# A change to a kernel

A Trainium2 kernel in Tile for eight cores. Each change is traced through the code before it is run; then its result is given, and at the end why.

## The inputs

From the reference program:

~~~python
D_MODEL = 1024
BATCH = 1
SEQ = 512
DEPTH = 1
ATTN_HEADS = 8
ATTN_KV_HEADS = 2
ATTN_GROUP = ATTN_HEADS // ATTN_KV_HEADS
HEAD_DIM = 64
WINDOW = 128
BLOCK = 128
NUM_BUCKETS = 32
MAX_DISTANCE = 128
GLA_HEADS = 4
GLA_KEY_DIM = D_MODEL // 2
GLA_VAL_DIM = D_MODEL
GLA_HEAD_K = GLA_KEY_DIM // GLA_HEADS
GLA_HEAD_V = GLA_VAL_DIM // GLA_HEADS
GLA_GATE_RANK = 16
GLA_GATE_TAU = 16.0
GLA_CHUNK = 64
D_FF = -(-8 * D_MODEL // (3 * 256)) * 256
PLE_DIM = 256
EPS = 1e-6
SPLITS = (ATTN_HEADS * HEAD_DIM, ATTN_KV_HEADS * HEAD_DIM, ATTN_KV_HEADS * HEAD_DIM,
          GLA_KEY_DIM, GLA_KEY_DIM, GLA_VAL_DIM, GLA_GATE_RANK, GLA_VAL_DIM,
          D_MODEL, D_MODEL)
D_IN = (ATTN_HEADS * HEAD_DIM + 2 * ATTN_KV_HEADS * HEAD_DIM + 2 * GLA_KEY_DIM
        + 2 * GLA_VAL_DIM + GLA_GATE_RANK + 2 * D_MODEL)
kernel_name = "hybrid_swa_gla_gated_merge"
_first_inputs = setup_float32
_narrow_inputs = setup_float32
~~~

The reference program's inputs, by name, type and shape, before any split over the cores:

~~~text
x: bfloat16 [1, 512, 1024]
p: bfloat16 [1, 1, 512, 256]
w_in: bfloat16 [1, 1024, 5904]
w_gk2: bfloat16 [1, 16, 512]
b_gk: bfloat16 [1, 512]
sinks: bfloat16 [1, 8]
rel_table: bfloat16 [32, 8]
w_proj_attn: bfloat16 [1, 512, 1024]
w_proj_gla: bfloat16 [1, 1024, 1024]
gla_norm: bfloat16 [1, 256]
w_out: bfloat16 [1, 1024, 1024]
norm_mix: bfloat16 [1, 1024]
norm_ffn: bfloat16 [1, 1024]
w_ffn_in: bfloat16 [1, 1024, 5632]
w_ffn_out: bfloat16 [1, 2816, 1024]
norm_ple: bfloat16 [1, 1024]
w_ple_gate: bfloat16 [1, 1024, 1024]
w_ple: bfloat16 [1, 256, 1024]
norm_final: bfloat16 [1024]
~~~

## The kernel

This version passes the check below.

~~~python
import contextlib
import math
import numpy as np
import ml_dtypes
import concourse.bass as bass
from concourse import mybir
from concourse.libnrt import ArmIdentity, logical_to_physical_core_id
from concourse.kernels.custom_comms.operand import get_peer_info
BF = mybir.dt.bfloat16
F32 = mybir.dt.float32
U16 = mybir.dt.uint16
ACT = mybir.ActivationFunctionType
ALU = mybir.AluOpType
POOL = mybir.EngineType.Pool
GROUPS = [list(range(8))]
ALL = ("core_a", "core_b", "hbm")
TG = ("core_a", "core_b")
LN_EXP = "natural_log_exp_and_others"
EXP_TANH = "exp_and_others"
SILU_TANH = "silu_and_others"
D = 1024
S = 512
EPS = 1e-6
ZMIN = -160.0
FF = 1408
EXT = 384
WINDOW = 4
def input_shard_spec():
    return {
        "p": (None, None, TG, None),
        "w_gk2": (None, None, TG),
        "b_gk": (None, TG),
        "sinks": (None, ALL),
        "rel_table": (None, ALL),
        "w_proj_attn": (None, None, "hbm"),
        "w_proj_gla": (None, None, "hbm"),
        "w_out": (None, "hbm", None),
        "w_ffn_out": (None, "hbm", None),
        "w_ple_gate": (None, None, "hbm"),
        "w_ple": (None, None, "hbm"),
        "norm_final": ("hbm",),
    }
def _bucket(dist):
    if dist < 16:
        return dist
    large = 16 + int(np.float32(np.log(np.float32(dist / 16.0))) / np.float32(math.log(8.0)) * np.float32(16))
    return min(large, 31)
def _onehot():
    t = np.zeros((33, EXT), dtype=np.float32)
    for m in range(EXT):
        dist = 255 - m
        if 0 <= dist < 128:
            t[_bucket(dist), m] = -1.0
        else:
            t[32, m] = 1e30
    return t.astype(ml_dtypes.bfloat16)
def kernel(tc, ins, outs):
    nc = tc.nc
    V, A, PE, G, SP = nc.vector, nc.scalar, nc.tensor, nc.gpsimd, nc.sync
    out = outs[0]
    c_onehot = nc.inline_tensor(_onehot(), name="c_onehot")
    with contextlib.ExitStack() as stk:
        sb = stk.enter_context(tc.sbuf_pool(name="sb", bufs=1))
        rot = stk.enter_context(tc.sbuf_pool(name="rot", bufs=2))
        dr = stk.enter_context(tc.tile_pool(name="dr", bufs=1, space=bass.MemoryType.DRAM))
        pp = stk.enter_context(tc.psum_pool(name="pp", bufs=1))
        stk.enter_context(tc.manual_schedule())
        def T(shape, dt, name):
            return sb.tile(shape, dt, name=name)
        BANKS = {"mm": 4, "acc": 2, "tr": 2}
        def bank(tag="mm", dt=F32, name=None):
            return pp.tile([128, 512 if dt == F32 else 1024], dt, tag=tag, bufs=BANKS[tag], name=name or tag)
        early_cm = tc.sbuf_pool(name="early", bufs=1)
        early = early_cm.__enter__()
        def E(shape, dt, name):
            return early.tile(shape, dt, name=name)
        loads = []
        def wload(dst, src):
            d = SP.dma_start(out=dst, in_=src)
            if len(loads) >= WINDOW:
                tc.add_manual_dep(
                    d.ins, loads[-WINDOW].ins.name,
                    mybir.DependencyInfo(mybir.DependencyClass.Sync, mybir.DependencyReason.DATA), reason="load window",
                )
            loads.append(d)
        def rsqrt(dst, src, scale=1.0):
            A.activation(dst, src, ACT.Ln, bias=epst[:], scale=scale)
            A.activation(dst, dst, ACT.Exp, scale=-0.5)
        x_sb = E([128, 4, D], BF, "x_sb")
        xr = ins["x"][0].rearrange("(t p) d -> p t d", p=128)
        vecA = E([9, 128], BF, "vecA")
        tab = E([32, 1], BF, "tab")
        onehot = E([33, EXT], BF, "onehot")
        w_gk = E([128, 8, 16], BF, "w_gk")
        w_gk2 = E([16, 128], BF, "w_gk2")
        win = ins["w_in"][0].rearrange("(k p) n -> p k n", p=128)
        A.dma_start(out=vecA[0:8, :], in_=ins["norm_mix"][0].rearrange("(k p) -> k p", p=128))
        for t in range(4):
            SP.dma_start(out=x_sb[:, t, :], in_=xr[:, t, :])
        A.preload_act_table_set(LN_EXP)
        zero = T([128, 512], BF, "zero")
        V.memset(zero[:], 0.0)
        epst = T([128, 1], F32, "epst")
        V.memset(epst[:], EPS)
        lnhalf = T([128, 1], F32, "lnhalf")
        V.memset(lnhalf[:], math.log(0.5))
        ident = T([128, 128], BF, "ident")
        G.memset(ident[:], 0.0)
        G.affine_select(out=ident[:], in_=ident[:], compare_op=ALU.not_equal, fill=1.0, base=0, pattern=[[-1, 128]], channel_multiplier=1)
        tabx = E([33, 128], BF, "tabx")
        G.dma_start(out=tab[:], in_=ins["rel_table"][:, :])
        G.dma_start(out=onehot[:], in_=c_onehot[:])
        G.dma_start(out=w_gk2[:], in_=ins["w_gk2"][0])
        G.dma_start(out=vecA[8:9, :], in_=ins["b_gk"][:, :])
        G.memset(tabx[32:33, :], 1.0)
        mask = E([128, 512], BF, "mask")
        dT = E([128, 512], BF, "dT")
        G.memset(dT[:], 0.0)
        G.memset(mask[:], 1.0)
        G.affine_select(out=mask[:], in_=mask[:], compare_op=ALU.is_ge, fill=0.0, base=0, pattern=[[0, 4], [1, 128]], channel_multiplier=-1)
        G.tensor_copy(tabx[0:32, :], tab[:].to_broadcast([32, 128]))
        def warmup(n):
            ps = bank("mm", name="warm")
            for _ in range(n):
                PE.matmul(ps[:], lhsT=zero[:, 0:128], rhs=zero[:], start=True, stop=True)
        SP.dma_start(out=w_gk[:], in_=win[:, :, 2816:2832])
        pid = SP.partition_id()
        hh = SP.snap(pid // 2)
        par = SP.snap(pid % 2)
        kvh = SP.snap(pid // 4)
        def wcols(dst, start, n):
            wload(dst, win[:, :, bass.ds(start, n)])
        w_qk = E([128, 8, 128], BF, "w_qk")
        w_kg = E([128, 8, 128], BF, "w_kg")
        w_qg = E([128, 8, 128], BF, "w_qg")
        w_tm = E([128, 8, 320], BF, "w_tm")
        wcols(w_kg[:], 1280 + hh * 128, 128)
        wcols(w_qg[:], 768 + hh * 128, 128)
        wcols(w_qk[:, :, 0:64], pid * 64, 64)
        wcols(w_qk[:, :, 64:128], 512 + kvh * 64, 64)
        wcols(w_tm[:, :, 0:128], 1792 + pid * 128, 128)
        wcols(w_tm[:, :, 128:192], 640 + kvh * 64, 64)
        wcols(w_tm[:, :, 192:320], 2832 + pid * 128, 128)
        sink_b = E([128, 1], BF, "sink_b")
        SP.dma_start(out=sink_b[:], in_=ins["sinks"][0].partition_broadcast(128))
        vecB = E([18, 128], BF, "vecB")
        SP.dma_start(out=vecB[0:8, :], in_=ins["norm_ffn"][0].rearrange("(k p) -> k p", p=128))
        SP.dma_start(out=vecB[8:16, :], in_=ins["norm_ple"][0].rearrange("(k p) -> k p", p=128))
        SP.dma_start(out=vecB[16:18, :], in_=ins["gla_norm"][0].rearrange("(k p) -> k p", p=128))
        w_ga = T([128, 8, 512], BF, "w_ga")
        w_gg = T([128, 8, 512], BF, "w_gg")
        w_pa = T([128, 4, 512], BF, "w_pa")
        w_pg = T([128, 8, 512], BF, "w_pg")
        p_sb = E([128, 256], BF, "p_sb")
        w_pl = E([128, 2, 512], BF, "w_pl")
        w_o = T([128, 4, D], BF, "w_o")
        w1 = T([128, 8, 2 * FF], BF, "w1")
        nf = T([128, 512], BF, "nf")
        for h in range(4):
            wload(w_ga[:, 2 * h : 2 * h + 2, :], win[:, 2 * h : 2 * h + 2, bass.ds(3856 + par * 512, 512)])
        for h in range(4):
            wload(w_gg[:, 2 * h : 2 * h + 2, :], win[:, 2 * h : 2 * h + 2, bass.ds(4880 + par * 512, 512)])
        wpa_r = ins["w_proj_attn"][0].rearrange("(r p) n -> p r n", p=128)
        for h in range(2):
            wload(w_pa[:, 2 * h : 2 * h + 2, :], wpa_r[:, 2 * h : 2 * h + 2, :])
        wload(p_sb[:], ins["p"][0, 0])
        wload(w_pl[:], ins["w_ple"][0].rearrange("(k p) n -> p k n", p=128))
        wpg_r = ins["w_proj_gla"][0].rearrange("(r p) n -> p r n", p=128)
        for h in range(4):
            wload(w_pg[:, 2 * h : 2 * h + 2, :], wpg_r[:, 2 * h : 2 * h + 2, :])
        wo_r = ins["w_out"][0].rearrange("(k p) n -> p k n", p=128)
        for h in range(4):
            wload(w_o[:, h : h + 1, :], wo_r[:, h : h + 1, :])
        w1r = ins["w_ffn_in"][0].rearrange("(k p) n -> p k n", p=128)
        CH = [(0, 512), (512, 512), (1024, 384)]
        for off, n in CH:
            for base in (0, FF):
                for h in range(4):
                    ks = slice(2 * h, 2 * h + 2)
                    wload(w1[:, ks, base + off : base + off + n], w1r[:, ks, bass.ds(par * FF + 2 * base + off, n)])
        send_a = T([128, 8, 64], BF, "send_a")
        recv_a = T([128, 8, 64], BF, "recv_a")
        send_g = T([128, 8, 65], F32, "send_g")
        recv_g = T([128, 8, 65], F32, "recv_g")
        warmup(4)
        psx = [[bank("tr", BF), bank("tr", BF)], [bank("acc", BF), bank("acc", BF)]]
        def xT(t):
            for k in range(8):
                o = (k % 4) * 256 + (t % 2) * 128
                PE.transpose(psx[t // 2][k // 4][:, o : o + 128], x_sb[:, t, k * 128 : k * 128 + 128], ident[:])
        hT = E([128, 8, S], BF, "hT")
        vecTA = E([128, 8], F32, "vecTA")
        bgk = E([128, 1], F32, "bgk")
        def xev(tp, then=None):
            for k in range(4):
                if k == 1 and then:
                    then()
                for eng, kk in ((V, k), (A, k + 4)):
                    src = psx[tp][kk // 4][:, k * 256 : k * 256 + 256]
                    dst = hT[:, kk, tp * 256 : tp * 256 + 256]
                    if eng is V:
                        V.tensor_scalar(dst, src, vecTA[:, kk : kk + 1], None, ALU.mult)
                    else:
                        A.activation(dst, src, ACT.Copy, scale=vecTA[:, kk : kk + 1])
        ssq = E([128, 4], F32, "ssq")
        rsx = E([128, 4], F32, "rsx")
        rsh = E([128, 4], F32, "rsh")
        hilo = E([128, 4, 2], BF, "hilo")
        def ssq_act(t):
            junk = rot.tile([128, D], BF, tag="junk", bufs=1, name="junk")
            A.activation(junk[:], x_sb[:, t, :], ACT.Square, scale=1.0 / 32.0, accum_out=ssq[:, t : t + 1])
        def ssq_dve(t):
            junk = rot.tile([128, D], BF, tag="junkv", bufs=1, name="junkv")
            V.tensor_tensor_reduce(
                out=junk[:], in0=x_sb[:, t, :], in1=x_sb[:, t, :], scale=1.0 / D, scalar=0.0,
                op0=ALU.mult, op1=ALU.add, accum_out=ssq[:, t : t + 1],
            )
        psv = bank("mm", BF)
        PE.transpose(psv[:, 0:8], vecA[0:8, :], ident[0:8, 0:8])
        V.tensor_copy(vecTA[:], psv[:, 0:8])
        xT(0)
        ssq_act(0)
        xT(1)
        ssq_dve(1)
        ssq_act(2)
        xev(0)
        xT(2)
        xT(3)
        pse = bank("mm")
        PE.matmul(pse[:, 0:EXT], lhsT=tabx[:], rhs=onehot[:], start=True, stop=True)
        ssq_dve(3)
        A.activation(rsx[:], ssq[:], ACT.Ln, bias=epst[:])
        xev(1, lambda: A.activation(rsx[:], rsx[:], ACT.Exp, scale=-0.5))
        psk = bank("mm")
        pskg = bank("mm")
        def half(tp, w, ps):
            for k in range(8):
                c = slice(tp * 256, tp * 256 + 256)
                PE.matmul(ps[:, c], lhsT=w[:, k, :], rhs=hT[:, k, c], start=k == 0, stop=k == 7)
        half(0, w_gk, psk[0:16, :])
        half(0, w_kg, pskg)
        V.tensor_copy(hilo[:, :, 0], rsx[:])
        V.tensor_tensor(hilo[:, :, 1], rsx[:], hilo[:, :, 0], ALU.subtract)
        V.tensor_scalar(rsh[:], rsx[:], 0.5, None, ALU.mult)
        half(1, w_gk, psk[0:16, :])
        gkT = E([16, S], BF, "gkT")
        V.tensor_copy(gkT[:], psk[0:16, :])
        psr = bank("mm")
        for t in range(4):
            for i in range(2):
                PE.matmul(psr[:, t * 128 : t * 128 + 128], lhsT=hilo[:, t, i : i + 1].to_broadcast([128, 128]), rhs=ident[:], start=i == 0, stop=i == 1)
        def projT(w, ks, ps):
            for k in ks:
                PE.matmul(ps[:], lhsT=w[:, k, :], rhs=hT[:, k, :], start=k == 0, stop=k == 7)
        psz = bank("mm")
        PE.matmul(psz[:], lhsT=w_gk2[:], rhs=gkT[:], start=True, stop=True)
        psb = bank("tr", BF)
        PE.transpose(psb[:, 0:9], vecA[:], ident[0:9, 0:9])
        half(1, w_kg, pskg)
        rsB = E([128, S], F32, "rsB")
        A.activation(rsB[:], psr[:], ACT.Copy)
        gpid = G.partition_id()
        ghh = G.snap(gpid // 2)
        hT_own = E([128, 8, 128], BF, "hT_own")
        G.tensor_copy(hT_own[:], hT[:, :, bass.ds(ghh * 128, 128)])
        rso_h = T([128, 1], F32, "rso_h")
        G.tensor_copy(rso_h[:], rsh[:, bass.ds(ghh, 1)])
        sink = E([128, 1], F32, "sink")
        nsink = E([128, 1], F32, "nsink")
        G.tensor_copy(sink[:], sink_b[:])
        G.tensor_scalar(nsink[:], sink[:], -1.0, None, ALU.mult)
        V.tensor_copy(bgk[:], psb[:, 8:9])
        zc = rot.tile([128, S], F32, tag="dd", bufs=7, name="zc")
        V.tensor_tensor(zc[:], psz[:], rsB[:], ALU.mult)
        az = E([128, S], F32, "az")
        A.activation(az[:], zc[:], ACT.Abs, bias=bgk[:])
        A.activation(az[:], az[:], ACT.Exp, scale=-1.0)
        A.activation(az[:], az[:], ACT.Ln, bias=1.0)
        A.preload_act_table_set(EXP_TANH)
        zd = E([128, S], F32, "zd")
        kgT = E([128, S], BF, "kgT")
        qgT = E([128, S], BF, "qgT")
        qaT = E([64, S], BF, "qaT")
        kaT = E([64, S], BF, "kaT")
        gc = E([128, S], F32, "gc")
        V.tensor_scalar(zd[:], zc[:], bgk[:], ZMIN, ALU.add, ALU.max)
        V.tensor_tensor(kgT[:], pskg[:], rsB[:], ALU.mult)
        ext = E([128, EXT], BF, "ext")
        V.tensor_copy(ext[:], pse[:, 0:EXT])
        V.tensor_scalar(zd[:], zd[:], 0.0, None, ALU.min)
        V.tensor_tensor_scan(gc[:], zd[:], az[:], 0.0, ALU.add, ALU.subtract)
        scr = dr.tile([128 * EXT], BF, name="scr")
        G.dma_start(out=scr[:].rearrange("(p n) -> p n", p=128), in_=ext[:])
        nbias = E([128, 256], BF, "nbias")
        sap = scr[:]
        G.dma_start(out=nbias[:], in_=bass.AP(tensor=sap.tensor, offset=sap.offset + 127, ap=[[EXT - 1, 128], [1, 256]]))
        psqg = bank("mm")
        projT(w_qg, range(8), psqg)
        psq = bank("mm")
        projT(w_qk, range(8), psq)
        def gdiff(h, eng):
            nb = S // (2 * h)
            gv = gc[:].rearrange("p (b two h) -> p b two h", two=2, h=h)
            dd = rot.tile([128, S], F32, tag="dd", bufs=7, name="dd")
            dv = dd[:].rearrange("p (b two h) -> p b two h", two=2, h=h)
            ref = gv[:, :, 0, h - 1 : h].to_broadcast([128, nb, h])
            eng.tensor_tensor(dv[:, :, 0, :], ref, gv[:, :, 0, :], ALU.subtract)
            eng.tensor_tensor(dv[:, :, 1, :], gv[:, :, 1, :], ref, ALU.subtract)
            return dd
        def gexp(dd, h, scale=1.0 / 16.0):
            ee = rot.tile([128, S], BF, tag="ee", bufs=3, name="ee")
            A.activation(ee[:], dd[:], ACT.Exp, scale=scale)
            return ee
        def gmul(ee, h):
            f = E([128, S], BF, f"f{h}")
            fv = f[:].rearrange("p (b two h) -> p b two h", two=2, h=h)
            ev = ee[:].rearrange("p (b two h) -> p b two h", two=2, h=h)
            kv = kgT[:].rearrange("p (b two h) -> p b two h", two=2, h=h)
            qv = qgT[:].rearrange("p (b two h) -> p b two h", two=2, h=h)
            V.tensor_tensor(fv[:, :, 0, :], ev[:, :, 0, :], kv[:, :, 0, :], ALU.mult)
            V.tensor_tensor(fv[:, :, 1, :], ev[:, :, 1, :], qv[:, :, 1, :], ALU.mult)
            return f
        gv16 = gc[:].rearrange("p (b h) -> p b h", h=16)
        dd0 = rot.tile([128, S], F32, tag="dd", bufs=7, name="dd0")
        V.tensor_tensor(dd0[:].rearrange("p (b h) -> p b h", h=16), gv16, gv16[:, :, 7:8].to_broadcast([128, 32, 16]), ALU.subtract)
        dd256 = gdiff(256, G)
        dd128 = gdiff(128, G)
        dd64 = gdiff(64, G)
        dd32 = gdiff(32, G)
        dd16 = gdiff(16, V)
        V.scalar_tensor_tensor(qgT[:], psqg[:], 128.0 ** -0.5, rsB[:], ALU.mult, ALU.mult)
        fq = E([128, S], BF, "fq")
        fk = E([128, S], BF, "fk")
        A.activation(fq[:], dd0[:], ACT.Exp, scale=1.0 / 16.0)
        A.activation(fk[:], dd0[:], ACT.Exp, scale=-1.0 / 16.0)
        ns = E([128, 4, 256], F32, "ns")
        nm = E([128, 4], F32, "nm")
        rsum = E([128, 4], F32, "rsum")
        es = E([128, 4], F32, "es")
        rden = E([128, 4], F32, "rden")
        pr = E([128, 4, 256], BF, "pr")
        prT = E([128, 8, 128], BF, "prT")
        va = E([128, 4, 192], BF, "va")
        so = E([128, 4, 128], F32, "so")
        def tm(t):
            ps = bank("acc" if t < 2 else "tr")
            for k in range(8):
                PE.matmul(ps[:, 0:192], lhsT=hT[:, k, t * 128 : t * 128 + 128], rhs=w_tm[:, k, 0:192], start=k == 0, stop=k == 7)
            A.activation(va[:, t, :], ps[:, 0:192], ACT.Copy, scale=rsx[:, t : t + 1])
        pss = [None] * 4
        def score(n):
            lo = 128 if n == 0 else 0
            pss[n] = pss[n - 2][:, 256:512] if n > 1 else bank("acc")
            PE.matmul(pss[n][:, lo:256], lhsT=qaT[:, n * 128 : n * 128 + 128], rhs=kaT[:, (n - 1) * 128 + lo : (n + 1) * 128], start=True, stop=True)
        def soft(n):
            lo = 128 if n == 0 else 0
            V.tensor_tensor_reduce(
                out=ns[:, n, lo:256], in0=pss[n][:, lo:256], in1=nbias[:, lo:256], scale=1.0, scalar=nsink[:],
                op0=ALU.add, op1=ALU.min, accum_out=nm[:, n : n + 1],
            )
            A.activation(pr[:, n, lo:256], ns[:, n, lo:256], ACT.Exp, bias=nm[:, n : n + 1], scale=-1.0, accum_out=rsum[:, n : n + 1])
        ee16 = gexp(dd16, 16)
        V.tensor_tensor(fk[:], fk[:], kgT[:], ALU.mult)
        V.tensor_tensor(fq[:], fq[:], qgT[:], ALU.mult)
        f16 = gmul(ee16, 16)
        ee256 = gexp(dd256, 256)
        f256 = gmul(ee256, 256)
        ee128 = gexp(dd128, 128)
        tm(0)
        f128 = gmul(ee128, 128)
        tm(1)
        V.scalar_tensor_tensor(qaT[:], psq[0:64, :], -0.125, rsB[0:64, :], ALU.mult, ALU.mult)
        V.tensor_tensor(kaT[:], psq[64:128, :], rsB[64:128, :], ALU.mult)
        ee64 = gexp(dd64, 64)
        f64 = gmul(ee64, 64)
        tm(2)
        ee32 = gexp(dd32, 32)
        f32_ = gmul(ee32, 32)
        tm(3)
        for n in range(4):
            score(n)
        soft(0)
        soft(1)
        sga = T([128, 512], BF, "sga")
        sgg = T([128, 512], BF, "sgg")
        def gate(w, s):
            ps = bank("mm")
            for k in range(8):
                PE.matmul(ps[:], lhsT=hT_own[:, k, :], rhs=w[:, k, :], start=k == 0, stop=k == 7)
            A.activation(s[:], ps[:], ACT.Tanh, scale=rso_h[:])
        col = stk.enter_context(contextlib.ExitStack())
        cc = col.enter_context(tc.collective(replica_groups=GROUPS, shared_outs=[recv_a[:], recv_g[:]], sems=2, stream="ea"))
        sem_a, sem_g = cc.sems
        aT = E([128, 4, 4, 128], BF, "aT")
        psd = bank("mm", name="psd")
        for j in range(4):
            b = 128 * j
            PE.matmul(psd[:, b : b + 128], lhsT=fk[:, b : b + 128], rhs=fq[:, b : b + 128], start=True, stop=True)
            for c in range(4):
                o = 32 * c
                PE.matmul(psd[o : o + 16, b + o + 16 : b + o + 32], lhsT=f16[:, b + o : b + o + 16], rhs=f16[:, b + o + 16 : b + o + 32], start=True, stop=True)
            for c in range(2):
                o = 64 * c
                PE.matmul(psd[o : o + 32, b + o + 32 : b + o + 64], lhsT=f32_[:, b + o : b + o + 32], rhs=f32_[:, b + o + 32 : b + o + 64], start=True, stop=True)
            PE.matmul(psd[0:64, b + 64 : b + 128], lhsT=f64[:, b : b + 64], rhs=f64[:, b + 64 : b + 128], start=True, stop=True)
        ps1 = bank("mm", name="ps1")
        for b in range(2):
            PE.matmul(ps1[:, b * 128 : b * 128 + 128], lhsT=f128[:, 256 * b : 256 * b + 128], rhs=f128[:, 256 * b + 128 : 256 * b + 256], start=True, stop=True)
        ps2 = bank("mm", name="ps2")
        for j in range(2):
            PE.matmul(ps2[:, j * 256 : j * 256 + 256], lhsT=f256[:, j * 128 : j * 128 + 128], rhs=f256[:, 256:512], start=True, stop=True)
        V.copy_predicated(dT[:], mask[:].bitcast(U16), psd[:])
        A.activation(aT[:].rearrange("p j i n -> p (j i) n")[:, 1:12:10, :], ps1[:, 0:256].rearrange("p (a n) -> p a n", a=2), ACT.Copy)
        A.activation(aT[:, 0:2, 2:4, :], ps2[:].rearrange("p (j i t) -> p j i t", j=2, i=2), ACT.Copy)
        soft(2)
        soft(3)
        def og(half):
            ps = bank("mm")
            for t in (2 * half, 2 * half + 1):
                o = (t % 2) * 128
                for k in range(8):
                    PE.matmul(ps[:, o : o + 128], lhsT=hT[:, k, t * 128 : t * 128 + 128], rhs=w_tm[:, k, 192:320], start=k == 0, stop=k == 7)
            e = rot.tile([128, 2, 128], F32, tag="oge", name="oge")
            for t in (2 * half, 2 * half + 1):
                A.activation(e[:, t % 2, :], ps[:, (t % 2) * 128 : (t % 2) * 128 + 128], ACT.Tanh, scale=rsh[:, t : t + 1])
            hs = slice(2 * half, 2 * half + 2)
            V.scalar_tensor_tensor(so[:, hs, :], e[:], 1.0, ps[:, 0:256].rearrange("p (i n) -> p i n", i=2), ALU.add, ALU.mult)
        sgd = send_g[:, :, 0:64].bitcast(BF).rearrange("p (t w) n -> p t w n", w=2)
        sgw = send_g[:].rearrange("p (t w) n -> p t w n", w=2)
        def glao(half):
            ps = bank("acc")
            for i in (2 * half, 2 * half + 1):
                c = slice((i % 2) * 128, (i % 2) * 128 + 128)
                for j in range(i + 1):
                    lhs = dT[:, i * 128 : i * 128 + 128] if j == i else aT[:, j, i, :]
                    PE.matmul(ps[:, c], lhsT=lhs, rhs=va[:, j, 0:128], start=j == 0, stop=j == i)
            hs = slice(2 * half, 2 * half + 2)
            for i in (2 * half, 2 * half + 1):
                c = slice((i % 2) * 128, (i % 2) * 128 + 128)
                V.scalar_tensor_tensor(sgd[:, i, 0, :], ps[:, c], rsx[:, i : i + 1], so[:, i, :], ALU.mult, ALU.mult)
            for i in (2 * half, 2 * half + 1):
                c = slice((i % 2) * 128, (i % 2) * 128 + 128)
                junk = rot.tile([128, 128], BF, tag="junk2", name="junk2")
                A.activation(junk[:], ps[:, c], ACT.Square, scale=1.0 / 16.0, accum_out=send_g[:, 2 * i, 64:65])
            (G if half == 0 else V).tensor_copy(sgw[:, hs, 1, :], sgw[:, hs, 0, :])
        og(0)
        V.tensor_scalar(es[:], nm[:], sink[:], None, ALU.add)
        A.activation(es[:], es[:], ACT.Exp)
        og(1)
        glao(0)
        glao(1)
        inc_g = cc.remote_dma_broadcast_einops(recv_g[:], send_g[:], remote_sem=sem_g, rearrange="R P S F -> S P R F")
        V.tensor_tensor(es[:], es[:], rsum[:], ALU.add)
        V.reciprocal(rden[:], es[:])
        pst = bank("tr", BF)
        for n in range(4):
            for j in range(2):
                if n == 0 and j == 0:
                    continue
                PE.transpose(pst[:, (2 * n + j) * 128 : (2 * n + j + 1) * 128], pr[:, n, j * 128 : j * 128 + 128], ident[:])
        V.tensor_copy(prT[:, 1:8, :], pst[:, 128:1024].rearrange("p (a b) -> p a b", b=128))
        psB = bank("acc", BF)
        PE.transpose(psB[:, 0:18], vecB[:], ident[0:18, 0:18])
        pso = bank("mm")
        for n in range(4):
            for i in range(1 if n == 0 else 0, 2):
                PE.matmul(pso[:, n * 64 : n * 64 + 64], lhsT=prT[:, 2 * n + i, :], rhs=va[:, n - 1 + i, 128:192], start=(i == 0 or n == 0), stop=i == 1)
        sav = send_a[:].rearrange("p (t w) n -> p t w n", w=2)
        for w in range(2):
            V.tensor_tensor(
                sav[:, :, w, :], pso[:, 0:256].rearrange("p (t n) -> p t n", t=4),
                rden[:].unsqueeze(2).to_broadcast([128, 4, 64]), ALU.mult,
            )
        inc_a = cc.remote_dma_broadcast_einops(recv_a[:], send_a[:], remote_sem=sem_a, rearrange="R P S F -> S P R F")
        vecTB = T([128, 18], F32, "vecTB")
        V.tensor_copy(vecTB[:, 0:16], psB[:, 0:16])
        V.tensor_scalar(vecTB[:, 16:18], psB[:, 16:18], 0.5, None, ALU.mult)
        gate(w_ga, sga)
        gate(w_gg, sgg)
        A.preload_act_table_set(LN_EXP)
        cc.wait_inc(sem_g, inc_g, acquire=[recv_g[:]])
        cc.wait_inc(sem_a, inc_a, acquire=[recv_a[:]])
        col.close()
        pw = T([128, 512], BF, "pw")
        pT = E([128, 256], BF, "pT")
        x_own = T([128, D], BF, "x_own")
        G.tensor_copy(x_own[:], x_sb[:, bass.ds(ghh, 1), :].rearrange("p t d -> p (t d)"))
        pst = bank("tr", BF)
        for k in range(2):
            PE.transpose(pst[:, k * 128 : k * 128 + 128], p_sb[:, k * 128 : k * 128 + 128], ident[:])
        V.tensor_copy(pT[:], pst[:, 0:256])
        ps = bank("acc")
        for k in range(2):
            PE.matmul(ps[:], lhsT=pT[:, k * 128 : k * 128 + 128], rhs=w_pl[:, k, :], start=k == 0, stop=k == 1)
        V.tensor_scalar(pw[:], ps[:], 0.5, None, ALU.mult)
        rg = T([128, 4], F32, "rg")
        rgv = recv_g[:].rearrange("p (h w) n -> p h w n", w=2)
        rgd = recv_g[:, :, 0:64].bitcast(BF)
        V.tensor_tensor(rg[:], rgv[:, :, 0, 64], rgv[:, :, 1, 64], ALU.add)
        rsqrt(rg[:], rg[:])
        early_cm.__exit__(None, None, None)
        late = stk.enter_context(tc.tile_pool(name="late", bufs=1, reuse_waits="tile"))
        def L(shape, dt, name):
            return late.tile(shape, dt, name=name)
        w2 = L([128, 11, D], BF, "w2")
        w2r = ins["w_ffn_out"][0].rearrange("(k p) n -> p k n", p=128)
        for f in range(11):
            wload(w2[:, f : f + 1, :], w2r[:, f : f + 1, :])
        w_pgt = L([128, 8, 512], BF, "w_pgt")
        wpgt_r = ins["w_ple_gate"][0].rearrange("(k p) n -> p k n", p=128)
        for h in range(4):
            wload(w_pgt[:, 2 * h : 2 * h + 2, :], wpgt_r[:, 2 * h : 2 * h + 2, :])
        wload(nf[:], ins["norm_final"][:].partition_broadcast(128))
        send_1 = L([128, D], BF, "send_1")
        recv_1 = L([128, D], BF, "recv_1")
        send_2 = L([128, D], BF, "send_2")
        recv_2 = L([128, D], BF, "recv_2")
        send_f = L([128, 257], F32, "send_f")
        recv_f = L([128, 8, 257], F32, "recv_f")
        G.memset(recv_f[:], 1.0)
        dg = L([128, 4, 128], BF, "dg")
        for h in range(4):
            if h < 2:
                V.tensor_scalar(dg[:, h, :], ident[:], rg[:, h : h + 1], None, ALU.mult)
            else:
                A.activation(dg[:, h, :], ident[:], ACT.Copy, scale=rg[:, h : h + 1])
        pot = [bank("mm", name="pot") for _ in range(2)]
        for h in range(4):
            for w in range(2):
                PE.matmul(pot[w][:, h * 128 : h * 128 + 128], lhsT=rgd[:, 2 * h + w, :], rhs=dg[:, h, :], start=True, stop=True)
        ogT = L([128, 2, 4, 128], BF, "ogT")
        A.activation(ogT[:, 0, :, :], pot[0][:].rearrange("p (h n) -> p h n", h=4), ACT.Copy, scale=vecTB[:, 16:17])
        V.tensor_scalar(ogT[:, 1, :, :], pot[1][:].rearrange("p (h n) -> p h n", h=4), vecTB[:, 17:18], None, ALU.mult)
        oaT = L([128, 512], BF, "oaT")
        pst = bank("tr", BF)
        rav = recv_a[:].rearrange("p r n -> p (r n)")
        for k in range(4):
            PE.transpose(pst[:, k * 128 : k * 128 + 128], rav[:, k * 128 : k * 128 + 128], ident[:])
        V.tensor_copy(oaT[:], pst[:, 0:512])
        ya = T([128, 512], F32, "ya")
        psa = bank("acc", name="psa")
        for k in range(4):
            PE.matmul(psa[:], lhsT=oaT[:, k * 128 : k * 128 + 128], rhs=w_pa[:, k, :], start=k == 0, stop=k == 3)
        V.scalar_tensor_tensor(ya[:], sga[:], 1.0, psa[:], ALU.add, ALU.mult)
        mx = L([128, 512], BF, "mx")
        mT = L([128, 512], BF, "mT")
        yg = rot.tile([128, 512], F32, tag="sg", name="yg")
        psg = [bank("mm", name="psg") for _ in range(2)]
        for c in range(2):
            cs = slice(256 * c, 256 * c + 256)
            for w in range(2):
                for h in range(4):
                    PE.matmul(psg[c][:, 0:256], lhsT=ogT[:, w, h, :], rhs=w_pg[:, 2 * h + w, cs], start=(w, h) == (0, 0), stop=(w, h) == (1, 3))
            V.scalar_tensor_tensor(yg[:, cs], sgg[:, cs], 1.0, psg[c][:, 0:256], ALU.add, ALU.mult)
            V.tensor_tensor(mx[:, cs], ya[:, cs], yg[:, cs], ALU.add)
        pst = bank("tr", BF)
        for k in range(4):
            PE.transpose(pst[:, k * 128 : k * 128 + 128], mx[:, k * 128 : k * 128 + 128], ident[:])
            if k == 1:
                warmup(2)
            if k % 2 == 1:
                A.activation(mT[:, (k - 1) * 128 : (k + 1) * 128], pst[:, (k - 1) * 128 : (k + 1) * 128], ACT.Copy, scale=0.5)
        def peer_arms(cc, parts):
            for arm in tc.SwitchCoreId([POOL], n=128):
                me = arm.logical % 8
                peer = ArmIdentity(logical_to_physical_core_id(arm.logical - me + (me ^ 1)), n=128)
                m = get_peer_info(arm.pa, peer.pa).peer_dma_mask
                assert bin(m).count("1") == 16
                for dst, src, sem in parts:
                    cc.remote_dma(dst, src, remote_sem=sem, pid=peer.pa.pnc, routing_id=peer.pa.rid, dma_engine_mask=m)
        HALF = [slice(0, 512), slice(512, 1024)]
        x1 = L([128, D], BF, "x1")
        t1 = L([128, D], BF, "t1")
        ps_o = [bank("acc"), bank("acc")]
        for kp in range(2):
            for h in range(2):
                for k in (2 * kp, 2 * kp + 1):
                    PE.matmul(ps_o[h][:], lhsT=mT[:, k * 128 : k * 128 + 128], rhs=w_o[:, k, HALF[h]], start=k == 0, stop=k == 3)
        with tc.collective(replica_groups=GROUPS, shared_outs=[recv_1[:]], sems=2, stream="e1") as cc:
            A.activation(send_1[:, HALF[0]], ps_o[0][:], ACT.Copy)
            V.tensor_copy(send_1[:, HALF[1]], ps_o[1][:])
            peer_arms(cc, [(recv_1[:, HALF[h]], send_1[:, HALF[h]], cc.sems[h]) for h in range(2)])
            for h in range(2):
                V.tensor_tensor(t1[:, HALF[h]], ps_o[h][:], x_own[:, HALF[h]], ALU.add)
            for h in range(2):
                cc.wait_inc(cc.sems[h], 16, acquire=[recv_1[:, HALF[h]]])
        warmup(10)
        def join(t, recv, b, h):
            V.tensor_tensor(b[:, HALF[h]], t[:, HALF[h]], recv[:, HALF[h]], ALU.add)
        def bT(b, hx, k0, k1, gain_col, eng):
            pst = bank("tr", BF)
            for k in range(k0, k1):
                PE.transpose(pst[:, (k - k0) * 128 : (k - k0 + 1) * 128], b[:, k * 128 : k * 128 + 128], ident[:])
            g = gain_col
            if eng is A:
                for k in range(k0, k1):
                    A.activation(hx[:, k, :], pst[:, (k - k0) * 128 : (k - k0 + 1) * 128], ACT.Copy, scale=vecTB[:, g + k : g + k + 1])
            else:
                V.tensor_tensor(
                    hx[:, k0:k1, :], pst[:, 0 : (k1 - k0) * 128].rearrange("p (k n) -> p k n", n=128),
                    vecTB[:, g + k0 : g + k1].unsqueeze(2).to_broadcast([128, k1 - k0, 128]), ALU.mult,
                )
        def sumsq(b, cols, acc):
            junk = rot.tile([128, D], BF, tag="junk", bufs=1, name="junk")
            n = cols.stop - cols.start
            A.activation(junk[:, 0:n], b[:, cols], ACT.Square, scale=1.0 / 32.0, accum_out=acc)
        h1 = L([128, 8, 128], BF, "h1")
        r1 = L([128, 1], F32, "r1")
        for h in range(2):
            join(t1, recv_1, x1, h)
            bT(x1, h1, 4 * h, 4 * h + 4, 0, A if h == 0 else V)
        sumsq(x1, slice(0, D), r1[:])
        rsqrt(r1[:], r1[:])
        A.preload_act_table_set(SILU_TANH)
        at = L([128, FF], BF, "at")
        acts = []
        def glu(ci):
            off, n = CH[ci]
            pg = bank("mm", name="pg")
            pu = bank("mm", name="pu")
            for k in range(8):
                PE.matmul(pg[:, 0:n], lhsT=h1[:, k, :], rhs=w1[:, k, off : off + n], start=k == 0, stop=k == 7)
            sg = rot.tile([128, 512], F32, tag="sg", name="sg")
            A.activation(sg[:, 0:n], pg[:, 0:n], ACT.Silu, scale=r1[:])
            for k in range(8):
                PE.matmul(pu[:, 0:n], lhsT=h1[:, k, :], rhs=w1[:, k, FF + off : FF + off + n], start=k == 0, stop=k == 7)
            ac = rot.tile([128, 512], BF, tag="ac", name="ac")
            V.scalar_tensor_tensor(ac[:, 0:n], pu[:, 0:n], r1[:], sg[:, 0:n], ALU.mult, ALU.mult)
            acts.append(ac)
        def actT(ci):
            off, n = CH[ci]
            pst = bank("tr", BF)
            for k in range(n // 128):
                PE.transpose(pst[:, k * 128 : k * 128 + 128], acts[ci][:, k * 128 : k * 128 + 128], ident[:])
            A.activation(at[:, off : off + n], pst[:, 0:n], ACT.Copy)
        ps_2 = [bank("acc"), bank("acc")]
        PIECE = [slice(0, 512), slice(512, 768), slice(768, 1024)]
        def ps_piece(i):
            return ps_2[i][:, 0 : PIECE[i].stop - PIECE[i].start]
        def down(i, fs):
            for f in fs:
                PE.matmul(ps_piece(i), lhsT=at[:, f * 128 : f * 128 + 128], rhs=w2[:, f, PIECE[i]], start=f == 0, stop=f == 10)
        x2 = L([128, D], BF, "x2")
        t2 = L([128, D], BF, "t2")
        glu(0)
        glu(1)
        actT(0)
        glu(2)
        A.preload_act_table_set(LN_EXP)
        actT(1)
        down(0, range(0, 8))
        actT(2)
        h2 = L([128, 8, 128], BF, "h2")
        q2 = L([128, 3], F32, "q2")
        rh = L([128, 1], F32, "rh")
        xp = L([128, 512], BF, "xp")
        vpar = V.snap(V.partition_id() % 2)
        def send_piece(cc, i):
            c = PIECE[i]
            A.activation(send_2[:, c], ps_piece(i), ACT.Copy)
            peer_arms(cc, [(recv_2[:, c], send_2[:, c], cc.sems[i])])
            V.tensor_tensor(t2[:, c], ps_piece(i), x1[:, c], ALU.add)
            cc.wait_inc(cc.sems[i], 16, acquire=[recv_2[:, c]])
        def join2(i):
            V.tensor_tensor(x2[:, PIECE[i]], t2[:, PIECE[i]], recv_2[:, PIECE[i]], ALU.add)
        with tc.collective(replica_groups=GROUPS, shared_outs=[recv_2[:]], sems=3, stream="e2") as cc:
            ps_2.append(bank("mm", name="ps_2c"))
            down(1, range(0, 7))
            down(0, range(8, 11))
            send_piece(cc, 0)
            down(1, range(7, 11))
            join2(0)
            send_piece(cc, 1)
            down(2, range(0, 6))
            bT(x2, h2, 0, 4, 8, V)
            sumsq(x2, PIECE[0], q2[:, 0:1])
            down(2, range(6, 11))
            V.tensor_tensor(q2[:, 0:1], q2[:, 0:1], epst[:], ALU.add)
            join2(1)
            send_piece(cc, 2)
        ps_p = [bank("mm", name="ps_p") for _ in range(2)]
        def ple(c, ks):
            for k in ks:
                PE.matmul(ps_p[c][:, 0:256], lhsT=h2[:, k, :], rhs=w_pgt[:, k, 256 * c : 256 * c + 256], start=k == 0, stop=k == 7)
        bT(x2, h2, 4, 6, 8, V)
        sumsq(x2, PIECE[1], q2[:, 1:2])
        V.tensor_tensor(q2[:, 0:1], q2[:, 0:1], q2[:, 1:2], ALU.add)
        for c in range(2):
            ple(c, range(0, 6))
        join2(2)
        bT(x2, h2, 6, 8, 8, V)
        sumsq(x2, PIECE[2], q2[:, 2:3])
        A.activation(rh[:], q2[:, 2:3], ACT.Ln, bias=q2[:, 0:1])
        A.activation(rh[:], rh[:], ACT.Exp, scale=-0.5, bias=lnhalf[:])
        A.preload_act_table_set(EXP_TANH)
        V.tensor_tensor(xp[:], pw[:], x2[:, bass.ds(vpar * 512, 512)], ALU.add)
        for c in range(2):
            ple(c, range(6, 8))
        th = L([128, 512], BF, "th")
        x3 = L([128, 512], BF, "x3")
        fs = L([128, 2], F32, "fs")
        send_fb = send_f[:].bitcast(BF)
        with tc.collective(replica_groups=GROUPS, shared_outs=[recv_f[:]], sems=1, stream="ef") as cc:
            (s,) = cc.sems
            for c in range(2):
                cs = slice(256 * c, 256 * c + 256)
                A.activation(th[:, cs], ps_p[c][:, 0:256], ACT.Tanh, scale=rh[:])
                V.tensor_tensor(th[:, cs], th[:, cs], pw[:, cs], ALU.mult)
                V.tensor_tensor(x3[:, cs], th[:, cs], xp[:, cs], ALU.add)
                V.tensor_tensor(send_fb[:, cs], x3[:, cs], nf[:, cs], ALU.mult)
            for c in range(2):
                cs = slice(256 * c, 256 * c + 256)
                junk = rot.tile([128, D], BF, tag="junk", bufs=1, name="junk")
                A.activation(junk[:, 0:256], x3[:, cs], ACT.Square, scale=1.0 / 32.0, accum_out=fs[:, c : c + 1])
            V.tensor_tensor(send_f[:, 256:257], fs[:, 0:1], fs[:, 1:2], ALU.add)
            for arm in tc.SwitchCoreId([POOL], n=128):
                me = arm.logical % 8
                root = ArmIdentity(logical_to_physical_core_id(arm.logical - me), n=128)
                m = get_peer_info(arm.pa, root.pa).peer_dma_mask
                for part in (slice(0, 128), slice(128, 257)):
                    cc.remote_dma(recv_f[:, me, part], send_f[:, part], remote_sem=s, pid=root.pa.pnc, routing_id=root.pa.rid, dma_engine_mask=m)
                if me == 0:
                    tot = 0
                    for r in range(8):
                        src = ArmIdentity(logical_to_physical_core_id(arm.logical + r), n=128)
                        tot += bin(get_peer_info(src.pa, arm.pa).peer_dma_mask).count("1")
                    cc.wait_inc(s, 2 * tot, acquire=[recv_f[:]])
        A.preload_act_table_set(LN_EXP)
        rf = L([128, 4], F32, "rf")
        rq = recv_f[:].rearrange("p (t w) n -> p t w n", w=2)
        V.tensor_tensor(rf[:], rq[:, :, 0, 256], rq[:, :, 1, 256], ALU.add)
        rsqrt(rf[:], rf[:])
        ot = L([128, 4, D], BF, "ot")
        for t in range(4):
            o = ot[:, t, :].rearrange("p (w n) -> p w n", w=2)
            i = recv_f[:].bitcast(BF)[:, 2 * t : 2 * t + 2, 0:512]
            if t == 1:
                A.activation(o, i, ACT.Copy, scale=rf[:, t : t + 1])
                A.dma_start(out=out[0, t * 128 : t * 128 + 128, :], in_=ot[:, t, :])
            else:
                V.tensor_scalar(o, i, rf[:, t : t + 1], None, ALU.mult)
                SP.dma_start(out=out[0, t * 128 : t * 128 + 128, :], in_=ot[:, t, :])
~~~

## The check

Each version is built for the chip and then run in the instruction-level simulator with its race detector on. The run must end, and the outputs must be finite and agree with the reference within bounds. A version can fail by a data race, a semaphore race, a deadlock, NaN or inf, wrong values, a read of memory that it has not written, or a refusal by the build. The simulator fills memory that was never written with NaN and refuses most reads of bytes that still belong to an earlier tile. Tile gives a tile its slot at its first write; tiles of one tag take their slots in the order in which the code first writes them, while other ready work may be reordered; a deadlock over slots is found when the kernel is built.

## Change 1, to the kernel above

~~~diff
--- before.py
+++ after.py
@@ -112,6 +112,8 @@
         G.dma_start(out=onehot[:], in_=c_onehot[:])
         G.dma_start(out=w_gk2[:], in_=ins["w_gk2"][0])
         G.dma_start(out=vecA[8:9, :], in_=ins["b_gk"][:, :])
+        sink_b = E([128, 1], BF, "sink_b")
+        G.dma_start(out=sink_b[:], in_=ins["sinks"][0].partition_broadcast(128))
         G.memset(tabx[32:33, :], 1.0)
         mask = E([128, 512], BF, "mask")
         dT = E([128, 512], BF, "dT")
@@ -119,6 +121,10 @@
         G.memset(mask[:], 1.0)
         G.affine_select(out=mask[:], in_=mask[:], compare_op=ALU.is_ge, fill=0.0, base=0, pattern=[[0, 4], [1, 128]], channel_multiplier=-1)
         G.tensor_copy(tabx[0:32, :], tab[:].to_broadcast([32, 128]))
+        sink = E([128, 1], F32, "sink")
+        nsink = E([128, 1], F32, "nsink")
+        G.tensor_copy(sink[:], sink_b[:])
+        G.tensor_scalar(nsink[:], sink[:], -1.0, None, ALU.mult)
         def warmup(n):
             ps = bank("mm", name="warm")
             for _ in range(n):
@@ -141,8 +147,6 @@
         wcols(w_tm[:, :, 0:128], 1792 + pid * 128, 128)
         wcols(w_tm[:, :, 128:192], 640 + kvh * 64, 64)
         wcols(w_tm[:, :, 192:320], 2832 + pid * 128, 128)
-        sink_b = E([128, 1], BF, "sink_b")
-        SP.dma_start(out=sink_b[:], in_=ins["sinks"][0].partition_broadcast(128))
         vecB = E([18, 128], BF, "vecB")
         SP.dma_start(out=vecB[0:8, :], in_=ins["norm_ffn"][0].rearrange("(k p) -> k p", p=128))
         SP.dma_start(out=vecB[8:16, :], in_=ins["norm_ple"][0].rearrange("(k p) -> k p", p=128))
@@ -242,6 +246,10 @@
         V.tensor_copy(hilo[:, :, 0], rsx[:])
         V.tensor_tensor(hilo[:, :, 1], rsx[:], hilo[:, :, 0], ALU.subtract)
         V.tensor_scalar(rsh[:], rsx[:], 0.5, None, ALU.mult)
+        ext = E([128, EXT], BF, "ext")
+        V.tensor_copy(ext[:], pse[:, 0:EXT])
+        scr = dr.tile([128 * EXT], BF, name="scr")
+        G.dma_start(out=scr[:].rearrange("(p n) -> p n", p=128), in_=ext[:])
         half(1, w_gk, psk[0:16, :])
         gkT = E([16, S], BF, "gkT")
         V.tensor_copy(gkT[:], psk[0:16, :])
@@ -263,12 +271,11 @@
         ghh = G.snap(gpid // 2)
         hT_own = E([128, 8, 128], BF, "hT_own")
         G.tensor_copy(hT_own[:], hT[:, :, bass.ds(ghh * 128, 128)])
+        nbias = E([128, 256], BF, "nbias")
+        sap = scr[:]
+        G.dma_start(out=nbias[:], in_=bass.AP(tensor=sap.tensor, offset=sap.offset + 127, ap=[[EXT - 1, 128], [1, 256]]))
         rso_h = T([128, 1], F32, "rso_h")
         G.tensor_copy(rso_h[:], rsh[:, bass.ds(ghh, 1)])
-        sink = E([128, 1], F32, "sink")
-        nsink = E([128, 1], F32, "nsink")
-        G.tensor_copy(sink[:], sink_b[:])
-        G.tensor_scalar(nsink[:], sink[:], -1.0, None, ALU.mult)
         V.tensor_copy(bgk[:], psb[:, 8:9])
         zc = rot.tile([128, S], F32, tag="dd", bufs=7, name="zc")
         V.tensor_tensor(zc[:], psz[:], rsB[:], ALU.mult)
@@ -285,15 +292,8 @@
         gc = E([128, S], F32, "gc")
         V.tensor_scalar(zd[:], zc[:], bgk[:], ZMIN, ALU.add, ALU.max)
         V.tensor_tensor(kgT[:], pskg[:], rsB[:], ALU.mult)
-        ext = E([128, EXT], BF, "ext")
-        V.tensor_copy(ext[:], pse[:, 0:EXT])
         V.tensor_scalar(zd[:], zd[:], 0.0, None, ALU.min)
         V.tensor_tensor_scan(gc[:], zd[:], az[:], 0.0, ALU.add, ALU.subtract)
-        scr = dr.tile([128 * EXT], BF, name="scr")
-        G.dma_start(out=scr[:].rearrange("(p n) -> p n", p=128), in_=ext[:])
-        nbias = E([128, 256], BF, "nbias")
-        sap = scr[:]
-        G.dma_start(out=nbias[:], in_=bass.AP(tensor=sap.tensor, offset=sap.offset + 127, ap=[[EXT - 1, 128], [1, 256]]))
         psqg = bank("mm")
         projT(w_qg, range(8), psqg)
         psq = bank("mm")
@@ -350,7 +350,7 @@
         pss = [None] * 4
         def score(n):
             lo = 128 if n == 0 else 0
-            pss[n] = pss[n - 2][:, 256:512] if n > 1 else bank("acc")
+            pss[n] = pss[n - 2][:, 256:512] if n > 1 else bank("tr")
             PE.matmul(pss[n][:, lo:256], lhsT=qaT[:, n * 128 : n * 128 + 128], rhs=kaT[:, (n - 1) * 128 + lo : (n + 1) * 128], start=True, stop=True)
         def soft(n):
             lo = 128 if n == 0 else 0
@@ -369,18 +369,27 @@
         tm(0)
         f128 = gmul(ee128, 128)
         tm(1)
-        V.scalar_tensor_tensor(qaT[:], psq[0:64, :], -0.125, rsB[0:64, :], ALU.mult, ALU.mult)
-        V.tensor_tensor(kaT[:], psq[64:128, :], rsB[64:128, :], ALU.mult)
         ee64 = gexp(dd64, 64)
         f64 = gmul(ee64, 64)
         tm(2)
         ee32 = gexp(dd32, 32)
         f32_ = gmul(ee32, 32)
         tm(3)
-        for n in range(4):
-            score(n)
-        soft(0)
-        soft(1)
+        def og(half):
+            ps = bank("mm")
+            for t in (2 * half, 2 * half + 1):
+                o = (t % 2) * 128
+                for k in range(8):
+                    PE.matmul(ps[:, o : o + 128], lhsT=hT[:, k, t * 128 : t * 128 + 128], rhs=w_tm[:, k, 192:320], start=k == 0, stop=k == 7)
+            e = rot.tile([128, 2, 128], F32, tag="oge", name="oge")
+            for t in (2 * half, 2 * half + 1):
+                A.activation(e[:, t % 2, :], ps[:, (t % 2) * 128 : (t % 2) * 128 + 128], ACT.Tanh, scale=rsh[:, t : t + 1])
+            hs = slice(2 * half, 2 * half + 2)
+            V.scalar_tensor_tensor(so[:, hs, :], e[:], 1.0, ps[:, 0:256].rearrange("p (i n) -> p i n", i=2), ALU.add, ALU.mult)
+        og(0)
+        og(1)
+        V.scalar_tensor_tensor(qaT[:], psq[0:64, :], -0.125, rsB[0:64, :], ALU.mult, ALU.mult)
+        V.tensor_tensor(kaT[:], psq[64:128, :], rsB[64:128, :], ALU.mult)
         sga = T([128, 512], BF, "sga")
         sgg = T([128, 512], BF, "sgg")
         def gate(w, s):
@@ -409,22 +418,11 @@
         ps2 = bank("mm", name="ps2")
         for j in range(2):
             PE.matmul(ps2[:, j * 256 : j * 256 + 256], lhsT=f256[:, j * 128 : j * 128 + 128], rhs=f256[:, 256:512], start=True, stop=True)
+        for n in range(4):
+            score(n)
         V.copy_predicated(dT[:], mask[:].bitcast(U16), psd[:])
         A.activation(aT[:].rearrange("p j i n -> p (j i) n")[:, 1:12:10, :], ps1[:, 0:256].rearrange("p (a n) -> p a n", a=2), ACT.Copy)
         A.activation(aT[:, 0:2, 2:4, :], ps2[:].rearrange("p (j i t) -> p j i t", j=2, i=2), ACT.Copy)
-        soft(2)
-        soft(3)
-        def og(half):
-            ps = bank("mm")
-            for t in (2 * half, 2 * half + 1):
-                o = (t % 2) * 128
-                for k in range(8):
-                    PE.matmul(ps[:, o : o + 128], lhsT=hT[:, k, t * 128 : t * 128 + 128], rhs=w_tm[:, k, 192:320], start=k == 0, stop=k == 7)
-            e = rot.tile([128, 2, 128], F32, tag="oge", name="oge")
-            for t in (2 * half, 2 * half + 1):
-                A.activation(e[:, t % 2, :], ps[:, (t % 2) * 128 : (t % 2) * 128 + 128], ACT.Tanh, scale=rsh[:, t : t + 1])
-            hs = slice(2 * half, 2 * half + 2)
-            V.scalar_tensor_tensor(so[:, hs, :], e[:], 1.0, ps[:, 0:256].rearrange("p (i n) -> p i n", i=2), ALU.add, ALU.mult)
         sgd = send_g[:, :, 0:64].bitcast(BF).rearrange("p (t w) n -> p t w n", w=2)
         sgw = send_g[:].rearrange("p (t w) n -> p t w n", w=2)
         def glao(half):
@@ -443,13 +441,14 @@
                 junk = rot.tile([128, 128], BF, tag="junk2", name="junk2")
                 A.activation(junk[:], ps[:, c], ACT.Square, scale=1.0 / 16.0, accum_out=send_g[:, 2 * i, 64:65])
             (G if half == 0 else V).tensor_copy(sgw[:, hs, 1, :], sgw[:, hs, 0, :])
-        og(0)
-        V.tensor_scalar(es[:], nm[:], sink[:], None, ALU.add)
-        A.activation(es[:], es[:], ACT.Exp)
-        og(1)
+        soft(0)
         glao(0)
         glao(1)
         inc_g = cc.remote_dma_broadcast_einops(recv_g[:], send_g[:], remote_sem=sem_g, rearrange="R P S F -> S P R F")
+        for n in range(1, 4):
+            soft(n)
+        V.tensor_scalar(es[:], nm[:], sink[:], None, ALU.add)
+        A.activation(es[:], es[:], ACT.Exp)
         V.tensor_tensor(es[:], es[:], rsum[:], ALU.add)
         V.reciprocal(rden[:], es[:])
         pst = bank("tr", BF)
~~~

### Trace

1. The diff in order.
 - `sink_b` is created earlier, and its load moves from the SP queue to the G queue.
 - `sink` and `nsink` move to follow the `tabx` copy on G.
 - The SP load of `sink_b` is deleted.
 - `ext` (reads `pse`) and the `scr` store move ahead of `gkT`.
 - The `nbias` load moves to follow `hT_own`; the old copies of these lines go.
 - `score` draws tag "tr" instead of "acc".
 - `og` and its two calls move ahead of `qaT`/`kaT`, which follow them; psq stays live longer.
 - The scores move after `ps2`.
 - `soft(0)` precedes `glao(0)`; `soft(1..3)` and `es` follow the `inc_g` broadcast.

2. Sink chain. Is anything read before it is written? `G.dma_start(out=sink_b[:], ...)` is written ahead of `G.tensor_copy(sink[:], sink_b[:])`, then `nsink`. Readers are `soft` (`scalar=nsink[:]`) and `es`, both far later on V. The Trainium skill's DMA page says data has landed only at the full completion count; Tile tracks the tile and makes the copy wait for that count. The source is bf16 and `sink_b` is bf16, so there is no cast. All operands are SBUF, legal for G. The names are defined once, since the later definitions are removed.

3. `ext` and `pse`. The PE matmul into `pse` stands after `xT(3)`, before this V copy. It needs `tabx` and `onehot`, both from G lines that precede the new G wait on `ext`. G now stalls at the `scr` store until V finishes `ext`. Does V need G in between? V's preceding lines are `xev`, `ssq_dve(3)`, `hilo` and `rsh`, which need PE, ACT, SP loads and the early G constants only. No cycle.

4. `scr` to `nbias`. Does the store still precede the load? The store line comes first, then `partition_id`, `hT_own`, then the load through `sap.tensor`. Being on one queue would not make this load wait for the store's write; the order is Tile's dependency on the `scr` tensor. The last index is 127 + 127·383 + 255 = 49023, below 128·384 = 49152. `nbias` is first read in `soft(0)`, later.

5. Tag "mm", 4 slots. At `psz`, `pskg` and `psr` are live; `psk` is freed by `gkT` and `pse` by `ext`, both earlier in the text. `psqg` is freed by `qgT`, before `og(0)`. Live then: psq. og(0) makes two, og(1) three, `psd` four. `ps1` needs a release: og(0)'s bank goes after its two Tanh and the V `so` write, all printed earlier and dependent only on `hT`, `w_tm` and `rsh`. `ps2` takes og(1)'s or psq's, freed by `kaT`. V reaches those without needing `psd`, `ps1` or `ps2`. No cycle.

6. Tag "tr", 2 slots. Banks before: two `psx`, `psb` (read by `bgk`), `tm(2)`, `tm(3)` (freed by the ACT copies to `va`). score(0) and score(1) take the two; score(2) and score(3) use columns 256:512 of the same tiles. The next "tr" tile is `pst`, after soft(3), so all readers precede it. PE reaches `pst` after `glao`, and `glao` uses "acc", whose `tm(0)` and `tm(1)` are freed; `psB` then takes an "acc" slot after glao(0)'s readers. No cycle.

7. Does a later score damage an earlier one in its bank? Score(2) has `start=True`; the skill's PSUM page says that clears bits, not data, over the bank. Score(0) is one complete matmul, so nothing accumulates later. All four scores precede soft(0) in text, and Tile serializes same-bank pairs of PE and V, so there is no collision. soft(0) reads 128:256, which score(0) writes; the unwritten 0:128 of `pr` block 0 is skipped by `n == 0 and j == 0`.

8. `og` early. `so`, `rsh`, `hT` and `w_tm` are defined above; `e` draws two buffers, two calls. Tanh runs under EXP_TANH, loaded before. `qaT`/`kaT` come after `og` on V but before the scores on PE.

9. `soft` and `es`. Is `nm` complete at `es`? soft(0) stands before `glao(0)`, soft(1), soft(2) and soft(3) before `V.tensor_scalar(es[:], nm[:], ...)`. `rsum` is added after that, and `pr` is transposed after that. `send_g` is filled by `glao` (data, squares, copies on G and V) before `inc_g`, whose increments and waits keep their text.

10. Weighing: no step ended in a fault. The riskiest access is the "tr" score banks reused by `pst`, closed by `for n in range(1, 4): soft(n)` standing before `pst = bank("tr", BF)`. The arithmetic is the same with operands unchanged. The forecast is a pass.

Verdict before the run: it passes the check (chance of passing: 91 in 100).

### Result

The version passed the check.

## Why change 1 passed

A near version deadlocked:

~~~text
concourse.bass_interp.DeadlockException: Deadlock detected!
Tile acc_605 (needed by I-606, InstMatmult from kernel.py::434) is waiting for a slot of tag 'acc' (without tag= or offset=, a tile's tag is its name) of pool 'pp' (bufs=2); all of that tag's slots are held by acc_594, acc_596.
If the tiles on a line above must be live at the same time, raise bufs= for their tag or give some of them another tag.
Core 0, ins I-607, InstMatmult from kernel.py::434 deadlocked waiting for instruction I-606, InstMatmult from kernel.py::434 to start in instruction I-607
[cut]
~~~

From that version to this one:

~~~diff
--- before.py
+++ after.py
@@ -351,5 +351,5 @@
         def score(n):
             lo = 128 if n == 0 else 0
-            pss[n] = pss[n - 2][:, 256:512] if n > 1 else bank("acc")
+            pss[n] = pss[n - 2][:, 256:512] if n > 1 else bank("tr")
             PE.matmul(pss[n][:, lo:256], lhsT=qaT[:, n * 128 : n * 128 + 128], rhs=kaT[:, (n - 1) * 128 + lo : (n + 1) * 128], start=True, stop=True)
         def soft(n):
~~~

The easiest place to break is the slot that `ps = bank("acc")` in `glao(0)` needs. Each score tile serves two blocks: `pss[n - 2][:, 256:512]` puts score(2) in score(0)'s tile and score(3) in score(1)'s. `soft(0)` therefore releases neither tile; they go only after `soft(2)` and `soft(3)`, which now stand behind `glao(0)` and `glao(1)`.

In the near version `score` drew `bank("acc")`. With `bufs=2`, both slots stayed held when glao's matmul needed one. On V, `soft(1)` to `soft(3)` come after glao's `V.scalar_tensor_tensor(sgd[:, i, 0, :], ps[:, c], ...)`, which needs that matmul, so the wait closes into a cycle. The message says `acc_605` waits while `acc_594` and `acc_596` hold the slots; by the hunk headers line 434 is the matmul in `glao`, and the tiles of `tm(0)` and `tm(1)` are released by the ACT copies to `va`, so these are the glao tile and the two score tiles.

`bank("tr")` keeps it right. glao then takes the "acc" slots that the ACT copies to `va` for `tm(0)` and `tm(1)` free. The next "tr" tile, `pst`, is written only after all four `soft` calls in the code. The rule fits the message and the code: a slot is free only after its tile's last access, which for the score tiles is their last reader. Before change 1, every `soft` preceded glao, which protected "acc".

On a chip. No chip run of this version is shown, and a pass in the simulator leaves that open.

The trace in hindsight. The forecast was right. Step 6 decided it: it gave the scores the two "tr" slots, noted that score(2) and score(3) share those tiles, put every reader before `pst`, and found glao's "acc" slots freed from `tm(0)` and `tm(1)`. Step 4's index recounts to 127 + 48641 + 255 = 49023, below 49152, and step 5's "mm" count holds at four slots. Step 10 ranks the `pst` reuse as riskiest; the near run shows that the separation of the scores from glao's tag was the more fragile point, which step 6 had closed without working out the cycle that "acc" would give. The pass settles the slot doubts of steps 5 and 6 for this build.

To carry over. When consumers of a PSUM tile are moved behind another block on the same engine, find the tile's last reader, counting views that share it, and check that the block needs no more slots of that tile's tag at one time than `bufs` leaves beside the tiles still held.
